# A change to a kernel

A Trainium2 kernel in Tile. Each change is traced through the code before it is run; then its result is given, and at the end why.

## The reference

~~~python
import numpy as np
def setup_inputs():
    batch, m, k, n = 16, 512, 512, 512
    return {
        "a": np.random.randn(batch, k, m).astype(np.float32),
        "b": np.random.randn(batch, k, n).astype(np.float32),
    }
def reference(a: np.ndarray, b: np.ndarray) -> np.ndarray:
    return np.matmul(a.transpose(0, 2, 1), b).astype(np.float32)
import numpy as _np_drawn
_drawn = setup_inputs
def setup_inputs():
    _np_drawn.random.seed(125490926)
    return _drawn()
~~~

## The kernel

This version passes the check below.

~~~python
from contextlib import ExitStack
import concourse.bass as bass
import concourse.tile as tile
from concourse import bass_utils, mybir
from concourse._compat import with_exitstack
@with_exitstack
def kernel_body(
    ctx: ExitStack,
    tc: tile.TileContext,
    a: bass.AP,
    b: bass.AP,
    out: bass.AP,
):
    nc = tc.nc
    P = 128
    batch, K, M = a.shape
    _, _, N = b.shape
    KO = K // P
    MO = M // P
    f32 = mybir.dt.float32
    bf = mybir.dt.bfloat16
    a_v = a.rearrange("bat (ki ko) m -> bat ki ko m", ko=KO)
    b_v = b.rearrange("bat (ki ko) n -> bat ki ko n", ko=KO)
    out_v = out.rearrange("bat (mi mo) n -> bat mi mo n", mo=MO)
    LAG = 6
    NL = 5
    NB = 2
    NO = LAG + 2
    H = MO // 2
    pool = ctx.enter_context(tc.tile_pool(name="sb", bufs=1))
    psum = ctx.enter_context(tc.tile_pool(name="ps", bufs=1, space=bass.MemoryType.PSUM))
    a_ts = [pool.tile([P, KO, M], f32, name=f"a{j}") for j in range(NL)]
    b_ts = [pool.tile([P, KO, N], f32, name=f"b{j}") for j in range(NL)]
    abf_ts = [pool.tile([P, KO, M], bf, name=f"abf{j}") for j in range(NB)]
    bbf_ts = [pool.tile([P, KO, N], bf, name=f"bbf{j}") for j in range(NB)]
    o_ts = [pool.tile([P, MO, N], f32, name=f"o{j}") for j in range(NO)]
    ps_ts = [psum.tile([P, 2, N], f32, name=f"ps{j}") for j in range(NB * H)]
    s_a = [tc.alloc_semaphore(f"s_a{j}") for j in range(NL)]
    s_b = [tc.alloc_semaphore(f"s_b{j}") for j in range(NL)]
    s_o = [tc.alloc_semaphore(f"s_o{j}") for j in range(NO)]
    s_acast = tc.alloc_semaphore("s_acast")
    s_bcast = tc.alloc_semaphore("s_bcast")
    s_mm = tc.alloc_semaphore("s_mm")
    s_ev0 = tc.alloc_semaphore("s_ev0")
    s_ev1 = tc.alloc_semaphore("s_ev1")
    with tc.tile_critical(no_gpsimd_drain=True):
        def load(i):
            j = i % NL
            if i >= NL:
                nc.sync.wait_ge(s_acast, i - NL + 2)
            nc.sync.dma_start(a_ts[j][:], a_v[i]).then_inc(s_a[j], 16)
            nc.sync.dma_start(b_ts[j][:], b_v[i]).then_inc(s_b[j], 16)
        def store(i):
            nc.sync.wait_ge(s_ev1, i + 1)
            nc.sync.dma_start(out_v[i], o_ts[i % NO][:]).then_inc(s_o[i % NO], 16)
        for i in range(LAG):
            load(i)
        for i in range(batch):
            if i + LAG < batch:
                load(i + LAG)
            store(i)
        for j in range(NO):
            nc.sync.wait_ge(s_o[j], 16 * len(range(j, batch, NO)))
        for i in range(batch):
            n = 16 * (i // NL + 1)
            if i >= NB:
                nc.vector.wait_ge(s_mm, H * (i - NB + 1))
            nc.vector.wait_ge(s_a[i % NL], n)
            nc.vector.tensor_copy(out=abf_ts[i % NB][:], in_=a_ts[i % NL][:]).then_inc(s_acast, 1)
            nc.vector.wait_ge(s_b[i % NL], n)
            nc.vector.tensor_copy(out=bbf_ts[i % NB][:], in_=b_ts[i % NL][:]).then_inc(s_bcast, 1)
        nc.tensor.sem_inc(s_ev0, 1)
        with nc.tensor.Fori(0, batch // NB):
            for u in range(NB):
                a_m = abf_ts[u][:].rearrange("p ko (mi mo) -> p ko mo mi", mo=MO)
                nc.tensor.wait_ge(s_bcast, 1).then_inc(s_bcast, -1)
                nc.tensor.wait_ge(s_ev0, 1).then_inc(s_ev0, -1)
                for mo in range(MO):
                    for ko in range(KO):
                        mm = nc.tensor.matmul(
                            ps_ts[u * H + mo // 2][:, mo % 2, :],
                            a_m[:, ko, mo, :],
                            bbf_ts[u][:, ko, :],
                            start=(ko == 0),
                            stop=(ko == KO - 1),
                        )
                    if mo % 2:
                        mm.then_inc(s_mm, 1)
        for i in range(batch):
            if i >= NO:
                nc.scalar.wait_ge(s_o[i % NO], 16 * (i // NO))
            for h in range(H):
                nc.scalar.wait_ge(s_mm, H * i + h + 1)
                nc.scalar.copy(
                    out=o_ts[i % NO][:, 2 * h:2 * h + 2, :], in_=ps_ts[(i % NB) * H + h][:]
                ).then_inc(s_ev1 if h else s_ev0, 1)
_INS = ['a', 'b']
_OUTS = [((16, 512, 512), 'float32')]
def kernel(**inputs):
    import numpy as _np
    import concourse.bacc as _bacc
    import concourse.tile as _tile
    from concourse import mybir as _mybir
    from concourse.bass_utils import run_bass_kernel_spmd as _run
    nc = _bacc.Bacc("TRN2", target_bir_lowering=False, num_devices=1)
    arrays, args = {}, []
    for name in _INS:
        a = _np.ascontiguousarray(inputs[name])
        if a.dtype.kind in "iu":
            a = a.astype(_np.int64)
        arrays[f"in_{name}_dram"] = a
        args.append(nc.dram_tensor(f"in_{name}_dram", a.shape, _mybir.dt.from_np(a.dtype), kind="ExternalInput").ap())
    for i, (shape, dtype) in enumerate(_OUTS):
        dt = _mybir.dt.from_np(_np.dtype(dtype))
        args.append(nc.dram_tensor(f"out_{i}_dram", shape, dt, kind="ExternalOutput").ap())
    with _tile.TileContext(nc) as tc:
        kernel_body(tc, *args)
    r = _run(nc, [arrays], core_ids=[0])
    got = tuple(r.results[0][f"out_{i}_dram"] for i in range(len(_OUTS)))
    return got[0]
~~~

## The check

Each version is built for the chip and then run in the instruction-level simulator with its race detector on. The run must end, and the outputs must be finite and agree with the reference within bounds. A version can fail by a data race, a semaphore race, a deadlock, NaN or inf, wrong values, a read of memory that it has not written, or a refusal by the build. The simulator fills memory that was never written with NaN and refuses most reads of bytes that still belong to an earlier tile. Tile gives a tile its slot at its first write; tiles of one tag take their slots in the order in which the code first writes them, while other ready work may be reordered; a deadlock over slots is found when the kernel is built.

## Change 1, to the kernel above

~~~diff
--- before.py
+++ after.py
@@ -15,85 +15,98 @@
     P = 128
     batch, K, M = a.shape
     _, _, N = b.shape
-    KO = K // P
-    MO = M // P
     f32 = mybir.dt.float32
     bf = mybir.dt.bfloat16
-    a_v = a.rearrange("bat (ki ko) m -> bat ki ko m", ko=KO)
-    b_v = b.rearrange("bat (ki ko) n -> bat ki ko n", ko=KO)
-    out_v = out.rearrange("bat (mi mo) n -> bat mi mo n", mo=MO)
-    LAG = 6
-    NL = 5
+    G = 2
+    Q = P // G
+    R = K // Q
+    pairs = batch // G
+    a_v = a.rearrange("(pair g) (q r) m -> pair (g q) r m", g=G, r=R)
+    b_v = b.rearrange("(pair g) (q r) n -> pair (g q) r n", g=G, r=R)
+    out_v = out.rearrange("(pair g) (c t) n -> pair c g t n", g=G, t=M // P)
+    LAG = 3
+    NL = 3
     NB = 2
-    NO = LAG + 2
-    H = MO // 2
+    NO = LAG + 1
+    T = M // P
+    H = T // 2
     pool = ctx.enter_context(tc.tile_pool(name="sb", bufs=1))
     psum = ctx.enter_context(tc.tile_pool(name="ps", bufs=1, space=bass.MemoryType.PSUM))
-    a_ts = [pool.tile([P, KO, M], f32, name=f"a{j}") for j in range(NL)]
-    b_ts = [pool.tile([P, KO, N], f32, name=f"b{j}") for j in range(NL)]
-    abf_ts = [pool.tile([P, KO, M], bf, name=f"abf{j}") for j in range(NB)]
-    bbf_ts = [pool.tile([P, KO, N], bf, name=f"bbf{j}") for j in range(NB)]
-    o_ts = [pool.tile([P, MO, N], f32, name=f"o{j}") for j in range(NO)]
-    ps_ts = [psum.tile([P, 2, N], f32, name=f"ps{j}") for j in range(NB * H)]
+    a_ts = [pool.tile([P, R, M], f32, name=f"a{j}") for j in range(NL)]
+    b_ts = [pool.tile([P, R, N], f32, name=f"b{j}") for j in range(NL)]
+    abf_ts = [pool.tile([P, R, M], bf, name=f"abf{j}") for j in range(NB)]
+    bbf_ts = [pool.tile([P, R, N], bf, name=f"bbf{j}") for j in range(NB)]
+    o_ts = [pool.tile([P, G, T, N], f32, name=f"o{j}") for j in range(NO)]
+    dve_done = pool.tile([1, pairs], f32, name="dve_done")
+    act_done = pool.tile([1, pairs], f32, name="act_done")
+    ps_ts = [[psum.tile([P, 2, N], f32, name=f"ps{g}{h}") for h in range(H)] for g in range(G)]
     s_a = [tc.alloc_semaphore(f"s_a{j}") for j in range(NL)]
     s_b = [tc.alloc_semaphore(f"s_b{j}") for j in range(NL)]
     s_o = [tc.alloc_semaphore(f"s_o{j}") for j in range(NO)]
     s_acast = tc.alloc_semaphore("s_acast")
     s_bcast = tc.alloc_semaphore("s_bcast")
     s_mm = tc.alloc_semaphore("s_mm")
-    s_ev0 = tc.alloc_semaphore("s_ev0")
-    s_ev1 = tc.alloc_semaphore("s_ev1")
+    s_ev = [tc.alloc_semaphore(f"s_ev{h}") for h in range(H)]
+    s_out = tc.alloc_semaphore("s_out")
     with tc.tile_critical(no_gpsimd_drain=True):
         def load(i):
             j = i % NL
             if i >= NL:
-                nc.sync.wait_ge(s_acast, i - NL + 2)
+                nc.sync.wait_ge(s_acast, 2 * (i - NL) + 2)
             nc.sync.dma_start(a_ts[j][:], a_v[i]).then_inc(s_a[j], 16)
             nc.sync.dma_start(b_ts[j][:], b_v[i]).then_inc(s_b[j], 16)
         def store(i):
-            nc.sync.wait_ge(s_ev1, i + 1)
+            nc.sync.wait_ge(s_out, i + 1)
             nc.sync.dma_start(out_v[i], o_ts[i % NO][:]).then_inc(s_o[i % NO], 16)
         for i in range(LAG):
             load(i)
-        for i in range(batch):
-            if i + LAG < batch:
+        for i in range(pairs):
+            if i + LAG < pairs:
                 load(i + LAG)
             store(i)
         for j in range(NO):
-            nc.sync.wait_ge(s_o[j], 16 * len(range(j, batch, NO)))
-        for i in range(batch):
+            nc.sync.wait_ge(s_o[j], 16 * len(range(j, pairs, NO)))
+        for i in range(pairs):
             n = 16 * (i // NL + 1)
             if i >= NB:
-                nc.vector.wait_ge(s_mm, H * (i - NB + 1))
+                nc.vector.wait_ge(s_mm, G * H * (i - NB + 1))
             nc.vector.wait_ge(s_a[i % NL], n)
             nc.vector.tensor_copy(out=abf_ts[i % NB][:], in_=a_ts[i % NL][:]).then_inc(s_acast, 1)
             nc.vector.wait_ge(s_b[i % NL], n)
             nc.vector.tensor_copy(out=bbf_ts[i % NB][:], in_=b_ts[i % NL][:]).then_inc(s_bcast, 1)
-        nc.tensor.sem_inc(s_ev0, 1)
-        with nc.tensor.Fori(0, batch // NB):
+            nc.vector.memset(dve_done[:, i:i + 1], 0.0).then_inc(s_acast, 1)
+        for h in range(H):
+            nc.tensor.sem_inc(s_ev[h], 1)
+        with nc.tensor.Fori(0, pairs // NB):
             for u in range(NB):
-                a_m = abf_ts[u][:].rearrange("p ko (mi mo) -> p ko mo mi", mo=MO)
+                a_m = abf_ts[u][:].rearrange("p r (c t) -> p r t c", t=T)
                 nc.tensor.wait_ge(s_bcast, 1).then_inc(s_bcast, -1)
-                nc.tensor.wait_ge(s_ev0, 1).then_inc(s_ev0, -1)
-                for mo in range(MO):
-                    for ko in range(KO):
-                        mm = nc.tensor.matmul(
-                            ps_ts[u * H + mo // 2][:, mo % 2, :],
-                            a_m[:, ko, mo, :],
-                            bbf_ts[u][:, ko, :],
-                            start=(ko == 0),
-                            stop=(ko == KO - 1),
-                        )
-                    if mo % 2:
-                        mm.then_inc(s_mm, 1)
-        for i in range(batch):
+                for h in range(H):
+                    nc.tensor.wait_ge(s_ev[h], 1).then_inc(s_ev[h], -1)
+                    for t in (2 * h, 2 * h + 1):
+                        for r in range(R):
+                            for g in range(G):
+                                rows = slice(g * Q, (g + 1) * Q)
+                                mm = nc.tensor.matmul(
+                                    ps_ts[g][h][:, t % 2, :],
+                                    a_m[rows, r, t],
+                                    bbf_ts[u][rows, r, :],
+                                    start=(r == 0),
+                                    stop=(r == R - 1),
+                                )
+                                if t % 2 and r == R - 1:
+                                    mm.then_inc(s_mm, 1)
+        for i in range(pairs):
             if i >= NO:
                 nc.scalar.wait_ge(s_o[i % NO], 16 * (i // NO))
             for h in range(H):
-                nc.scalar.wait_ge(s_mm, H * i + h + 1)
-                nc.scalar.copy(
-                    out=o_ts[i % NO][:, 2 * h:2 * h + 2, :], in_=ps_ts[(i % NB) * H + h][:]
-                ).then_inc(s_ev1 if h else s_ev0, 1)
+                for g in range(G):
+                    nc.scalar.wait_ge(s_mm, G * H * i + G * h + g + 1)
+                    ev = nc.scalar.copy(
+                        out=o_ts[i % NO][:, g, 2 * h:2 * h + 2, :], in_=ps_ts[g][h][:]
+                    )
+                ev.then_inc(s_ev[h], 1)
+            nc.scalar.memzero(act_done[:, i:i + 1]).then_inc(s_out, 1)
 _INS = ['a', 'b']
 _OUTS = [((16, 512, 512), 'float32')]
 def kernel(**inputs):
~~~

### Trace

1. Hunks in order.
- Views: `G=2`, `Q=64`, `R=8`, `pairs=8`; two batches share a tile, 64 partitions each; `out_v` becomes `pair c g t n`.
- Constants: `LAG=3`, `NL=3`, `NB=2`, `NO=4`, `T=4`, `H=2`.
- Tiles: `a_ts`, `b_ts`, `abf_ts`, `bbf_ts` are `[128,8,512]`; `o_ts` is `[128,2,4,512]`; new `dve_done`, `act_done`; `ps_ts[g][h]`, four tiles, no longer indexed by `u`.
- Semaphores: `s_ev[0..1]` and `s_out` replace `s_ev0`, `s_ev1`.
- SP: load waits `s_acast >= 2*(i-NL)+2`; store waits on `s_out`.
- DVE: `s_mm` threshold rescaled; new `memset` increments `s_acast`.
- PE: two seeds, a wait per `h`, 64-row matmuls alternating `g`.
- ACT: four copies per pair; `memzero` increments `s_out`.

2. SBUF per partition. fp32 `[8,512]` is 16384 B, bf16 8192 B.
- `a_ts`, `b_ts`: 6 × 16384 = 98304.
- `abf_ts`, `bbf_ts`: 4 × 8192 = 32768.
- `o_ts`: 4 × 16384 = 65536.
- Sum 196608 B = 192 KiB, plus two 32 B rows with padding.
The passing kernel holds 10 × 8192 + 4 × 4096 + 8 × 8192 = 163840 B. The Trainium skill, "SBUF — State Buffer", gives about 208 KiB usable on trn2, so about 16 KiB remain. PSUM: four tiles of `[128,2,512]` fp32, two banks each, exactly 8 banks.

3. Indices. Partition `g*64+q`, row `r` holds `a[2*pair+g, q*8+r, :]`, and `b` uses the same split, so summing over `q` (64 partitions) and `r` (8 matmuls) covers all 512 values of k. `"p r (c t) -> p r t c"` gives m = 4c+t; `a_m[rows, r, t]` is `[64,128]` with step 4, so output partition c is m = 4c+t. `out_v` splits m as `(c t)` with `t=4`, matching `o_ts[c, g, t, n]`. The merge `(g q)` needs the batch stride, 512×512, to equal 64 × 8×512 = 262144; it does. Values are right.

4. Row tiles. `a_m[rows]` and `bbf_ts[u][rows]` both start at partition 0 or 64, a legal row position, bf16 in SBUF, output at PSUM partition 0. Do two row tiles write one bank? `g=0` writes only `ps_ts[0][h]`, `g=1` only `ps_ts[1][h]`, distinct tiles. Each `[:, t % 2, :]` is one whole bank with one group, opened by `start=(r == 0)`, so interleaving over `g` clears no foreign bits.

5. Load against casts. `s_acast` gains 2 per pair: the a-cast makes 2p+1, the memset 2p+2. `load(3)` waits for 2, `load(5)` for 6, `load(7)` for 10. Value 2 needs the memset of pair 0, which follows the b-cast of pair 0, and pair 0 owns slot 0. The passing kernel protected `b_ts` the same way in form, through the next DVE instruction, and the DVE queue is strict FIFO. The new carrier is a one-element memset, though, so cover of the b-cast's read of `b_ts[0]` rests on in-order completion on DVE. This is the same question as step 8, in write-after-read form.

6. Casts against matmuls. `s_mm` gains 4 per pair (`t` = 1, 3, times two `g`). Pair 2 waits for 4, pair 7 for 24: all matmuls of pair i−2 are done, since the fourth increment sits on that pair's last matmul and matmuls complete in program order by the Trainium skill, "TensorE: Matmul & The Clock Gate". `s_bcast` keeps its consume-one pattern: 8 increments, 4 × 2 decrements.

7. PSUM hand-over.
- ACT pair 0, `h=0`, `g=0` waits `s_mm >= 1`: the matmul `t=1, r=7, g=0`, the last write to `ps_ts[0][0]`. `g=1` waits for 2. `h=1` waits for 3 and 4. Pair 7 waits for 29 to 32, and the total is 32.
- While ACT reads `ps_ts[0][0]`, PE writes `ps_ts[1][0]` or the `h=1` tiles, other banks.
- PE reuse: `s_ev[h]` is seeded to 1, consumed by pair 0, refilled by the `g=1` copy of pair 0, consumed by pair 1. It never exceeds 1, because ACT's copy for pair p waits on matmuls that follow PE's decrement for p.
- The increment sits only on the `g=1` copy. The `g=0` copy, reading `ps_ts[0][h]`, carries none; it precedes an equal-sized copy on the same FIFO queue. The passing kernel covers its `h=1` tile similarly, through the next pair's first copy.

8. Store against evacuation. Before, `store` waited on `s_ev1`, attached to the last copy itself. Now: `nc.sync.wait_ge(s_out, i + 1)`, with `nc.scalar.memzero(act_done[:, i:i + 1]).then_inc(s_out, 1)`. The last copy into `o_ts[i % NO][:, 1, 2:4, :]` increments `s_ev[1]`, on which only PE waits. Can the memzero finish while that 1024-column copy still writes? The increment is attached to an engine instruction, not a nop, and ACT's queue is strict FIFO. In the passing kernel the `h=0` copy's write is likewise covered for the store only by a later ACT instruction's increment, so the accepted ordering is completion of a later instruction on the same engine. The Trainium skill does not say in so many words that ACT completes in order; a streaming pipe of one element per cycle that starts the memzero behind the copy ends it behind the copy. The residual risk is a detector that treats the two differently, which the printed lines give no ground for.

9. New operands. `dve_done[:, i:i + 1]` and `act_done[:, i:i + 1]` are fp32, partition 0, a distinct 4-byte element per pair, never read under those names. How `nc.scalar.memzero` lowers is not in the printed lines; by its name it writes zeros.

10. `o_ts` reuse. ACT pair 4 waits `s_o[0] >= 16`, pair 7 `s_o[3] >= 16`: the stores of pairs 0 and 3. Final waits are 32 on each slot, two stores each. `s_a[j]` thresholds: pair 3 needs 32, pair 6 needs 48; a slot's next load is gated by step 5, so one DMA is in flight per semaphore.

11. Deadlock. SP order: loads 0–2, load 3, store 0, load 4, store 1, … Load 3 needs the casts of pair 0, free. Load 5 needs pair 2's memset, which needs `s_mm >= 4`, PE pair 0, free by the seeds. Load 7 needs cast 4, which needs load 4 and PE pair 2, which needs ACT pair 1, which waits on no store. ACT pair 4 needs store 0, issued before load 4. No cycle forms.

12. Weighing. Space fits, indices agree, banks are disjoint per row tile, counts match. The riskiest access is the store's read of `o_ts`, closed by `nc.sync.wait_ge(s_out, i + 1)` on the memzero behind the last copy; next are the reload of `b_ts` behind the memset and the unseen lowering of `memzero`. The forecast is a pass.

Verdict before the run: it passes the check (chance of passing: 66 in 100).

### Result

The version passed the check. It also gave the right result on a Trainium2 chip.

## Why change 1 passed

A near version failed with a data race:

~~~text
RaceCondition: Single-core race (core 0)
READ(o0_71) without proper synchronization with prior op WRITE(o0_71) which is Activation instruction #1, but this READ is only synchronized with Activation instructions through #0.
Prior Instruction I-314 : ACT TensorCopy wait:S[s_mm]>=1 out=[dt.float32@o0_71_set:[[4096, 128], [1, 1024]]] in=[dt.float32@ps00_77_set:[[1024, 128], [1, 1024]]] 
Current Instruction I-321 : ACT TensorCopy out=[dt.float32@act_done_76_set:[[1, 1], [1, 1]]] in=[dt.float32@o0_71_set:[[4096, 1], [1, 1]]]  update:S[s_out]++1
~~~

From that version to this one:

~~~diff
--- before.py
+++ after.py
@@ -38,6 +38,6 @@
     bbf_ts = [pool.tile([P, R, N], bf, name=f"bbf{j}") for j in range(NB)]
     o_ts = [pool.tile([P, G, T, N], f32, name=f"o{j}") for j in range(NO)]
-    dve_done = pool.tile([1, 1], f32, name="dve_done")
-    act_done = pool.tile([1, 1], f32, name="act_done")
+    dve_done = pool.tile([1, pairs], f32, name="dve_done")
+    act_done = pool.tile([1, pairs], f32, name="act_done")
     ps_ts = [[psum.tile([P, 2, N], f32, name=f"ps{g}{h}") for h in range(H)] for g in range(G)]
     s_a = [tc.alloc_semaphore(f"s_a{j}") for j in range(NL)]
@@ -75,5 +75,5 @@
             nc.vector.wait_ge(s_b[i % NL], n)
             nc.vector.tensor_copy(out=bbf_ts[i % NB][:], in_=b_ts[i % NL][:]).then_inc(s_bcast, 1)
-            nc.vector.memset(dve_done[:], 0.0).then_inc(s_acast, 1)
+            nc.vector.memset(dve_done[:, i:i + 1], 0.0).then_inc(s_acast, 1)
         for h in range(H):
             nc.tensor.sem_inc(s_ev[h], 1)
@@ -107,5 +107,5 @@
                     )
                 ev.then_inc(s_ev[h], 1)
-            nc.scalar.copy(out=act_done[:], in_=o_ts[i % NO][0:1, 0, 0, 0:1]).then_inc(s_out, 1)
+            nc.scalar.memzero(act_done[:, i:i + 1]).then_inc(s_out, 1)
 _INS = ['a', 'b']
 _OUTS = [((16, 512, 512), 'float32')]
~~~

The easiest place to break was the new signal between evacuation and store. `store` waits with `nc.sync.wait_ge(s_out, i + 1)`, and the last copy of a pair increments `s_ev[h]`, so `s_out` rides on a separate marker instruction on ACT. `nc.scalar.memzero(act_done[:, i:i + 1]).then_inc(s_out, 1)` names no `o_ts` operand, so it adds no read of `o_ts` behind the copies. It stands after all four copies, and the pass shows that the checker takes its increment as covering their writes. The chip run gave the right result.

The near version used `nc.scalar.copy(out=act_done[:], in_=o_ts[i % NO][0:1, 0, 0, 0:1])` as the marker. That is I-321 in the message: it reads `o0_71`, carries no wait, and updates `s_out`. I-314 is the copy with `wait:S[s_mm]>=1`, pair 0, `h=0`, `g=0`, which writes 1024 columns of `o0_71` from `ps00_77`, the read element among them.

The deciding rule comes from the message: an ACT read of what an earlier ACT instruction wrote needs synchronization, and queue order does not supply it. The Trainium skill, "VectorE: DVE Perf Modes", agrees for consecutive instructions, but reports for DVE that one intervening instruction removes the stale read. Here three copies intervene, so harm on the chip is open (not run).

The trace in hindsight. Step 8 decided it, with step 9: the marker follows the last copy and names no `o_ts` operand. Step 9 rested on the unprinted lowering of `memzero`, and step 8 on in-order completion on ACT, which it marked as unstated; step 5 leaned on the same order for DVE. The result settles, for the checker, that the memzero covers the store's read of `o_ts`, that the memset covers the reload of `b_ts`, that the `g=1` copy covers `ps_ts[0][h]`, and that 196608 B of main tiles fit. The trace never asked whether a marker that read `o_ts` would race, which is the near version's fault.

To carry over. When a completion increment moves onto a small marker instruction behind the real work inside `tile_critical`, check the marker's inputs: one that reads what the same engine wrote earlier needs a wait that covers that write, or an explicit drain, in between.
